# A change to a kernel

A Trainium2 kernel in raw Bass. Each change is traced through the code before it is run; then its result is given, and at the end why.

## The inputs

From the reference program:

~~~python
D_MODEL = 1024
BATCH = 1
SEQ = 256
DEPTH = 1
MEM_LEN = 256
CONV_CH = D_MODEL
CONV_K = 31
DIFF_HEADS = D_MODEL // 128
DIFF_HEAD_DIM = 64
DIFF_V_DIM = 2 * DIFF_HEAD_DIM
DIFF_WIDTH = DIFF_HEADS * DIFF_V_DIM
X_HEADS = 4
X_HEAD_DIM = D_MODEL // X_HEADS
X_WIDTH = X_HEADS * X_HEAD_DIM
N_BRANCH = 3
Q_BLOCK = 128
IN_SIZES = (
    2 * CONV_CH,
    CONV_CH,
    DIFF_WIDTH,
    DIFF_WIDTH,
    DIFF_WIDTH,
    DIFF_WIDTH,
    X_WIDTH,
    X_WIDTH,
    N_BRANCH * D_MODEL,
)
IN_COLS = sum(IN_SIZES)
IN_SPLITS = tuple(int(c) for c in np.cumsum(IN_SIZES)[:-1])
D_MIX = D_MODEL
SB_HEADS = 8
SB_HEAD_DIM = 64
D_SB = SB_HEADS * SB_HEAD_DIM
D_RG = D_MIX - D_SB
RG_BLOCKS = 8
RG_BLOCK_DIM = D_RG // RG_BLOCKS
CONV_WIDTH = 4
RG_C = 8.0
D_IN_PROJ = 3 * D_SB + 2 * D_RG
PEER_HEADS = 8
PEER_N_KEYS = 128
PEER_N_EXPERTS = PEER_N_KEYS * PEER_N_KEYS
PEER_D_KEY = 256
PEER_HALF = PEER_D_KEY // 2
PEER_TOPK = 16
TOKEN_CHUNK = 128
EPS = 1e-6
def setup_inputs(seed=0):
    out = dict(first_inputs(seed))
    for name, value in second_inputs(seed + 1).items():
        if name != "x":
            out[name + "_2"] = value
    return out
def setup_inputs(seed=0):
    import zlib
    import numpy as np
    out = dict(_drawn_inputs(seed))
    spreads = {}
    factors = {'mem_norm_g': 7.937,
     'conv_dw_b': 3.051,
     'conv_ln_g': 2.833,
     'conv_ln_b': 5.416,
     'diff_qn_g': 2.732,
     'diff_kn_g': 2.849,
     'lambda_q2': 200.0,
     'x_qn_g': 8.0,
     'x_kn_g': 8.0,
     'q_norm_2': 5.853,
     'k_norm_2': 5.684,
     'rg_b_a_2': 37.653,
     'rg_b_x_2': 23.326,
     'out_norm_sb_2': 12.649,
     'out_norm_rg_2': 13.187,
     'norm_ffn_2': 12.388,
     'lambda_q1': 3.922,
     'diff_subln_g': 3.641}
    for name, (base, spread) in spreads.items():
        noise = np.random.default_rng([zlib.crc32(name.encode()), seed]).standard_normal(out[name].shape)
        drawn = base * np.exp(spread * noise) if base else spread * noise
        out[name] = __import__('jax').numpy.asarray(drawn.astype(out[name].dtype))
    for name, factor in factors.items():
        out[name] = (out[name] * factor).astype(out[name].dtype)
    return out
~~~

## The kernel

This version passes the check below. Parts that the changes do not touch are left out, as marked.

~~~python
from contextlib import ExitStack
from functools import partial
from itertools import chain
import concourse.bass as bass
from concourse import mybir
P = 128
F32 = mybir.dt.float32
F32R = mybir.dt.float32r
U32 = mybir.dt.uint32
ALU = mybir.AluOpType
ACT = mybir.ActivationFunctionType
AX = mybir.AxisListType.X
LN = "natural_log"
LN_EXP, EXP_TANH = "natural_log_exp_and_others", "exp_and_others"
SQRT, GELU_TANH = "sqrt_and_others", "gelu_apprx_tanh_and_others"
T = 256
TT = T // P
D = 1024
KT = D // P
SLOT = 512
PIECE = 256
PIECES = SLOT // PIECE
# ... lines 23 to 36 left out
PEER_KEYS = 128
PEER_TOPK = 16
PEER_SIDES = 2 * PEER_HEADS
# ... lines 40 to 51 left out
VECTOR_AT = {}
# ... lines 53 to 63 left out
    def mark(self, kind, key=None, *others, by=1):
        value = self.values[kind] = self.values.get(kind, 0) + by
        for name in (("#" + kind, value), (kind, key), *others):
            self.names[name] = kind, value
        return self.sem(kind), by
# ... lines 69 to 73 left out
class Ring:
# ... lines 75 to 77 left out
    def take(self, use, place=None):
        i = self.n % len(self.buffers) if place is None else place
        self.n = i + 1
        self.place[use], self.prior[use], self.holder[i] = i, self.holder[i], use
        return self.buffers[i]
    def ap(self, use):
        return self.buffers[self.place[use]]
    def free(self, use):
        prior = self.prior[use]
        return None if prior is None else (self.name + " free", prior)
# ... lines 88 to 148 left out
    for p, (s, part) in enumerate(pieces):
        s.pieces.append(p)
    return slots, slot, pieces
def build(nc, known, x, mem, vectors, weights, rg_w_a, rg_w_x, norm_ffn, sub_keys_t, experts,
          out):
    with ExitStack() as ctx:
# ... lines 155 to 159 left out
        mark, now, at = marks.mark, marks.now, marks.at
# ... lines 161 to 172 left out
        ident, ones, ones64, later = (sb(n, [P]) for n in (
# ... lines 174 to 180 left out
            return [sb(f"{name}_{part}", [KT, columns], F32R, space) for part in ("hi", "lo")]
# ... lines 182 to 188 left out
        banks = Ring("bank", [psum(f"bank{i}", 512) for i in range(2)])
# ... lines 190 to 193 left out
        def tiles4(ap):
            return ap.rearrange("p (j t) -> p j t", j=4)
        def flat(ap):
            return ap.rearrange("p k t -> p (k t)")
        def v(name, i=0, n=1):
            first = VECTOR_AT[name][0]
# ... lines 200 to 214 left out
        inv_rms = {name: (cols(2 * TT).rearrange("p (h t) -> p h t", h=2), cols(TT))
# ... lines 216 to 234 left out
        y_tm, x_res, h3 = tm(big[3]), tm(big[5]), tm(big[3])
# ... lines 236 to 238 left out
        keys = big[7][:, :].rearrange("p (s n) -> p s n", s=PEER_SIDES)
# ... lines 240 to 249 left out
        SB_GROUPS = {"A": (0, (0, 1, 2, 3)), "B0": (1, (0, 1)), "B1": (1, (2, 3))}
        scores = {(t, i): half_of(flat(conv_acc[:, :, :]).rearrange("p (h n) -> p h n", h=16),
# ... lines 252 to 255 left out
        top_i = small[:, 32:64].bitcast(U32).rearrange("p (s k) -> p s k", s=2)
        top_f = small[:, 64:96].rearrange("p (s k) -> p s k", s=2)
# ... lines 258 to 260 left out
        place_f = [small[:, 192 + 16 * i:208 + 16 * i] for i in range(2)]
# ... lines 262 to 266 left out
        expert = [sel[:, t * 128:(t + 1) * 128].bitcast(U32) for t in range(TT)]
# ... lines 268 to 277 left out
        for use, place in (("x", 0), ("mem", 1), ("diff", 1), ("xg", 1), ("conv", 0), ("y", 1),
                           ("b2", 0), ("mix", 1), ("h3", 0)):
            pairs.take(use, place)
        for use in ("x sq0", "x sq1", "lambda", "th0", "th1", "mem sq0", "mem sq1", "q0", "k0",
                    "q1", "k1", "xq0", "xq1", "xk0", "xk1", "dn0", "dn1", "dg0", "dg1", "xg0",
                    "xg1", "mean", "var0", "var1", "rs", "z0", "z1", "cg0", "cg1", "xp0", "xp1",
                    "cp0", "cp1", "b2 sq0", "b2 sq1", "q2", "k2", "sbA", "sbB0", "mix rg",
                    "sbB1", "mix sA", "mix sB"):
            work.take(use)
        for use in (*(f"d{h}" for h in range(DIFF_HEADS)), *(f"x{h}" for h in range(X_HEADS))):
            probs.take(use)
            probs_t.take(use)
        HEAD_NORMS = {}
# ... lines 291 to 300 left out
        FIRST_UNDER = slot["pq1"].pieces[0]
# ... lines 302 to 310 left out
        RAW_FREE = {FIRST_UNDER + 4: ("rg out", None), FIRST_UNDER + 5: ("normed", "k2"),
                    FIRST_UNDER + 2: second_pair, FIRST_UNDER + 3: second_pair}
# ... lines 313 to 316 left out
        ROW_FREE = ([("xc", RG_TILES - 1), ("rg out", None), ("logits", "sbB1"), ("mixed", "sbB1")]
# ... lines 318 to 322 left out
        heads = [(t, h) for i in range(4) for t in range(TT) for h in (2 * i, 2 * i + 1)]
        picks = [(t, h * PEER_TOPK + j) for t, h in heads for j in range(PEER_TOPK)]
# ... lines 325 to 327 left out
        final_pick = {t: max(g for g in range(ALL_PICKS) if picks[g][0] == t) for t in range(TT)}
        for g in range(ALL_PICKS):
            UV.take(g)
        HALVED = (ALL_PICKS - 2, ALL_PICKS - 1)
        LAST = ALL_PICKS - 1
        final_sum = {t: max(g for g in range(LAST) if picks[g][0] == t) for t in range(TT)}
        half_rows = experts.rearrange("n (h d) -> (n h) d", h=2)
# ... lines 335 to 340 stand in the diff
        b2_scales, b2_inv = (work.ap("b2 sq1")[:, i * SLOT:i * SLOT + T] for i in range(2))
        b2_inv4 = b2_inv.unsqueeze(1).to_broadcast([P, 4, T])
        def pe(e):
            W = Reached(at)
            def products(s, part):
                unit = units.ap(s.name)
                in_hi, in_lo = pairs.ap(s.pair)
                p = s.pieces[part]
                for wait in W(("lo", p if p else "first half"),
# ... lines 350 to 357 left out
                for a, b in tiles:
                    if s.token_major:
                        k, here, to = (s.order[part * KT // PIECES + a], slice(b * P, (b + 1) * P),
                                       slice(b * SLOT, (b + 1) * SLOT))
                        hi_hi, hi_lo, lo_hi = (
                            (in_hi[:, k, here], w_hi[:, a, :]), (in_lo[:, k, here], w_hi[:, a, :]),
                            (in_hi[:, k, here], w_lo[:, a, :]))
                    else:
                        k, here, to = (s.order[b], slice(a * P, (a + 1) * P),
# ... lines 367 to 370 left out
                    first, final = k == s.order[0], k == s.order[-1]
                    for wait in W(("in_lo", s.pair, k), ("lo", p) if k >= KT // 2 else None):
# ... lines 373 to 391 left out
            def turn_half(pair, src, half, ready, place=None):
                name = f"{pair} turn{half}"
                unit = units.take(name, place)
                for bank in range(2):
                    for wait in W(*ready, units.free(name), ("ident", None)):
# ... lines 397 to 425 left out
            def head_turn(name):
                src, unit = tm_half(HEAD_NORMS[name][0]), units.take(name + " turn")
                for wait in W(("scaled heads", name), units.free(name + " turn")):
# ... lines 429 to 434 left out
                m.then_inc(*mark("turned heads", name))
# ... lines 436 to 456 left out
            def diff_turn(h):
                bank, p = banks.take(f"d{h} turn"), probs.ap(f"d{h}")
                for wait in W(("probs", f"d{h}"), banks.free(f"d{h} turn")):
# ... lines 460 to 515 left out
            def sb_logits(g, place):
                t, some = SB_GROUPS[g]
                unit = units.take(f"sb{g}", place)
                here = slice(t * P, (t + 1) * P)
# ... lines 520 to 551 left out
            def sb_values(g):
                t, some = SB_GROUPS[g]
                bank, lb = banks.take(f"sb{g} values"), sb_logs_at[g]
                for wait in W(("sb weights", g), ("values", "v2"), banks.free(f"sb{g} values")):
# ... lines 556 to 566 left out
            def rg_gate(i, place):
                unit = units.take(f"rg{i}", place)
                for wait in W(units.free(f"rg{i}"), *(("xc", j) for j in range(RG_TILES)),
# ... lines 570 to 574 left out
                m.then_inc(*mark("logits", f"rg{i}"))
            def spread_scales():
                bank = banks.take("b2 inv")
                for wait in W(("token scales", None), banks.free("b2 inv")):
# ... lines 579 to 581 left out
            def mix_sums(t):
# ... lines 583 to 589 left out
                for wait in W(("added up", "mix rg"), ("added up", name),
# ... lines 591 to 595 left out
            def by_tile(s, part, t, out, ready, first, final, done=()):
                in_hi, in_lo = pairs.ap(s.pair)
                here = slice(t * P, (t + 1) * P)
                w_hi, w_lo = (by_tokens(w) for w in split.ap(s.pieces[part]))
                for wait in W(("lo", s.pieces[part]), ready):
# ... lines 601 to 609 left out
            def mix_out(half, column, t, place=None):
# ... lines 611 to 616 left out
                ready = ("in_lo", "mix", "rg" if half == "rg" else "sA" if t == 0 else "sB")
# ... lines 618 to 622 left out
            def turn_tile(t, place):
                name = f"h3 turn{t}"
                unit = units.take(name, place)
                for wait in W(("x2", t), units.free(name), ("ident", None)):
                    e.wait_ge(*wait)
                for half in range(2):
                    for k in range(4 * half, 4 * half + 4):
                        m = e.transpose(unit[:, k * P:(k + 1) * P],
                                        x_res[:, t, k * P:(k + 1) * P], ident[:, :])
                    m.then_inc(*mark("turned", ("h3", t, half)))
            def first_queries(part, t):
                name = ("first queries", t)
                if part == 0:
                    banks.take(name)
                    for wait in W(banks.free(name)):
                        e.wait_ge(*wait)
# ... lines 639 to 662 stand in the diff
                    units.take(("y", t), t)
                unit = units.ap(("y", t))
                for wait in W(("diag", g), ("row", g) if g in HALVED else None,
                              units.free(("y", t)) if first else None):
                    e.wait_ge(*wait)
                for half in range(2):
                    m = e.matmul(unit[:, half * 512:(half + 1) * 512], diag_places[g % 12],
                                 UV.ap(g)[:, D + half * 512:D + (half + 1) * 512],
                                 start=first, stop=g == final_sum[t])
# ... lines 672 to 678 left out
            for n, s in enumerate(attention):
# ... lines 680 to 776 left out
        def act(e):
            W = Reached(at)
            held = [None]
            def table(*sets):
                if held[0] not in sets:
                    e.preload_act_table_set(sets[0])
                    held[0] = sets[0]
            def hi(p):
                if p < PIECES_ALL:
                    before_it = split.prior[p]
                    for wait in W(("loaded", p),
                                  None if before_it is None else ("piece", before_it)):
                        e.wait_ge(*wait)
                    e.copy(split.ap(p)[0][:, :, :], raw.ap(p)[:, :, :]).then_inc(*mark("hi", p))
# ... lines 791 to 816 left out
            def scale_tokens(name, dst, src):
                for half in range(2):
# ... lines 819 to 821 left out
                    e.activation(dst[:, 1, c], src[:, 1, c], ACT.Copy,
                                 scale=inv_rms[name][1][:, 1:2]).then_inc(
                        *mark("scaled_act", (name, half), ("scaled", name, half, 1)))
            def turn_input(pair, gain=None, ahead_of=(None, None), halves=range(2)):
                in_hi = pairs.ap(pair)[0]
                for half in halves:
# ... lines 828 to 830 left out
                    for bank in range(2):
# ... lines 832 to 840 left out
                        else:
                            for j in range(2):
                                to = (2 * bank + j) * T
                                e.activation(in_hi[:, k0 + j, :], unit[:, to:to + T], ACT.Copy,
                                             scale=v(gain, k0 + j)).then_inc(
# ... lines 846 to 896 left out
            def head_roots_by_tokens(name):
# ... lines 898 to 902 left out
                e.activation(head_rms, head_rms, ACT.Ln, bias=EPS6,
                             scale=1.0 / HEAD_NORMS[name][3]).then_inc(*mark("ln", name))
# ... lines 905 to 908 left out
            def head_gains(name):
# ... lines 910 to 913 left out
                for j in range(per_head):
                    a = e.activation(dst[:, j:4:per_head, :], unit[:, j:4:per_head, :], ACT.Copy,
                                     scale=gain[:, j:j + 1])
                a.then_inc(*mark("gained", name, ("normed", name),
                                ("unit free", name + " turn")))
            def log_mean(name, n, mean_over):
# ... lines 920 to 923 left out
                e.activation(sq[:, 0:n], unit[:, 0:n], ACT.Ln, bias=EPS6,
                             scale=1.0 / mean_over).then_inc(
# ... lines 926 to 960 left out
            def diff_exps(h):
                p, few = probs.ap(f"d{h}"), softmax_small[h % 2]
                table(LN_EXP, EXP_TANH)
                for wait in W(("tops", f"d{h}")):
# ... lines 965 to 971 left out
            def diff_turned(h):
                for wait in W(("probs_turned", f"d{h}"), probs_t.free(f"d{h}")):
                    e.wait_ge(*wait)
                e.copy(probs_t.ap(f"d{h}")[:, 0:384], banks.ap(f"d{h} turn")[:, 0:384]).then_inc(
                    *mark("probs_t", f"d{h}", ("bank free", f"d{h} turn")))
            def diff_attended(h):
                for wait in W(("mixed", f"d{h}")):
                    e.wait_ge(*wait)
                e.copy(q_cm[:, h, :], banks.ap(f"d{h} values")[:, 0:256]).then_inc(
# ... lines 981 to 986 left out
            def cross_exps(h):
# ... lines 988 to 990 left out
                for wait in W(("tops", f"x{h}")):
# ... lines 992 to 997 left out
            def cross_turned(h):
                for wait in W(("probs_turned", f"x{h}"), probs_t.free(f"x{h}")):
                    e.wait_ge(*wait)
                e.copy(probs_t.ap(f"x{h}")[:, :], banks.ap(f"x{h} turn")[:, :]).then_inc(
                    *mark("probs_t", f"x{h}", ("bank free", f"x{h} turn")))
            def cross_attended(h):
                for wait in W(("mixed", f"x{h}")):
                    e.wait_ge(*wait)
                e.copy(xq_cm[:, 2 * h:2 * h + 2, :],
                       banks.ap(f"x{h} values")[:, :].rearrange("p (j t) -> p j t", j=2)).then_inc(
                    *mark("attended", f"x{h}", ("bank free", f"x{h} values")))
            def half_tanh(name):
# ... lines 1010 to 1012 left out
                e.activation(work.ap(name)[:, :], units.ap(name)[:, :], ACT.Tanh,
                             scale=0.5).then_inc(*mark("tanh", name))
            def conv_silu(half):
# ... lines 1016 to 1018 left out
                e.activation(tiles4(work.ap(f"z{half}")[:, :]), half_of(conv_acc, half), ACT.Tanh,
                             scale=2.0).then_inc(*mark("tanh", f"z{half}"))
            def sb_logs(g):
# ... lines 1022 to 1027 left out
                e.activation(ln, ln, ACT.Exp, scale=-1.0).then_inc(*mark("act_step"))
# ... lines 1029 to 1036 left out
            def sb_attended(g):
                t, some = SB_GROUPS[g]
                here = slice(t * P, (t + 1) * P)
# ... lines 1040 to 1058 left out
            def mix_root(t):
# ... lines 1060 to 1064 left out
                e.activation(dst, src, ACT.Sqrt, bias=EPS6, scale=1.0 / D_SB).then_inc(
                    *mark("root", f"mix{t}", ("bank free", f"mix sums{t}")))
            def tile_squares(t):
                ss = inv_rms["h3"][1][:, t:t + 1]
                for wait in W(("x2", t), ("mixed", "sbB0"), ("const", None)):
                    e.wait_ge(*wait)
                e.activation(h3[:, t, :], x_res[:, t, :], ACT.Square, accum_out=ss).then_inc(
                    *mark("squares", ("h3", t)))
            def tile_root(t):
                ss = inv_rms["h3"][1][:, t:t + 1]
                table(SQRT)
                for wait in W(("squares", ("h3", t))):
                    e.wait_ge(*wait)
                e.activation(ss, ss, ACT.Sqrt, bias=EPS6, scale=1.0 / D).then_inc(
                    *mark("root", ("h3", t)))
            def turned_tile(t):
                here, unit = slice(t * P, (t + 1) * P), units.ap(f"h3 turn{t}")
                for half in range(2):
                    for wait in W(("turned", ("h3", t, half)), pairs.free("h3")):
                        e.wait_ge(*wait)
                    for k in range(4 * half, 4 * half + 4):
                        a = e.activation(pairs.ap("h3")[0][:, k, here], unit[:, k * P:(k + 1) * P],
# ... lines 1087 to 1121 stand in the diff
                for wait in W(("lowest", head)):
                    e.wait_ge(*wait)
                e.activation(weight[t][:, h * PEER_TOPK:(h + 1) * PEER_TOPK], best, ACT.Exp,
                             bias=lowest[t][:, h:h + 1],
                             accum_out=total[t][:, h:h + 1]).then_inc(*mark("pick_exps", head))
            def spread_value(g):
                t, n = picks[g]
                here = coef[t][:, n:n + 1]
                table(GELU_TANH)
                for wait in W(("dot", g)):
                    e.wait_ge(*wait)
                e.activation(here, here, ACT.Gelu_apprx_tanh).then_inc(*mark("gelu", g))
# ... lines 1134 to 1138 left out
                e.activation(diag_places[g % 12], ident[:, :], ACT.Copy, scale=here).then_inc(
# ... lines 1140 to 1142 left out
            table(SQRT)
# ... lines 1144 to 1147 left out
            for wait in W(("pool consts", None), ("ident", None)):
                e.wait_ge(*wait)
            e.copy(ident_r[:, :], ident[:, :])
            e.copy(mask_r[:, :], mask).then_inc(*mark("mask_r"))
# ... lines 1152 to 1158 left out
            e.activation(rg_u, rg_u, ACT.Exp, scale=-1.0).then_inc(*mark("lam_exp"))
            for s in slots[:4]:
                ahead(s)
                if s.name[:2] == "ub":
# ... lines 1163 to 1166 left out
                    e.activation(work.ap(f"th{i}")[:, :], units.ap(s.name)[:, :], ACT.Tanh,
                                 scale=0.5).then_inc(
# ... lines 1169 to 1173 left out
            for n, s in enumerate(attention):
# ... lines 1175 to 1195 left out
                else:
# ... lines 1197 to 1203 left out
                    e.activation(columns_of(merge[i // 2], i % 2), tm(units.ap(name)),
                                 ACT.Tanh, scale=0.5).then_inc(
# ... lines 1206 to 1237 left out
            e.activation(work.ap("mean")[:, 0:T], units.ap("mean")[:, 0:T], ACT.Copy,
                         scale=1.0 / D).then_inc(*mark("mean", None, ("unit free", "mean")))
# ... lines 1240 to 1251 left out
            e.activation(rs, units.ap("variance")[:, 0:T], ACT.Ln, bias=EPS5,
                         scale=1.0 / D).then_inc(*mark("ln", "rs", ("unit free", "variance")))
            for wait in W(("ln", "rs")):
                e.wait_ge(*wait)
            e.activation(rs, rs, ACT.Exp, scale=-0.5).then_inc(*mark("root", "rs"))
            table(EXP_TANH)
            hi(slot["cg0"].pieces[1] + 2)
            for half in range(2):
                for k in range(4 * half, 4 * half + 4):
                    for wait in W(("conv scaled", k)):
                        e.wait_ge(*wait)
                    e.activation(conv_acc[:, k, :], conv_acc[:, k, :], ACT.Identity,
                                 bias=v("conv_ln_b", k), scale=0.25).then_inc(
# ... lines 1265 to 1294 left out
            e.activation(inv_rms["b2"][1], inv_rms["b2"][1], ACT.Sqrt, bias=EPS6,
                         scale=1.0 / D).then_inc(*mark("root", "b2"))
            for wait in W(("inverse", "b2"), ("squares", "b2")):
                e.wait_ge(*wait)
            for t in range(TT):
                a = e.activation(b2_scales[:, t * P:(t + 1) * P], ident[:, :], ACT.Copy,
                                 scale=inv_rms["b2"][1][:, t:t + 1])
# ... lines 1302 to 1308 left out
            e.copy(b2_inv, banks.ap("b2 inv")[:, 0:T]).then_inc(
# ... lines 1310 to 1312 left out
            e.dma_start(keys, sub_keys_t).then_inc(*mark("load_keys", None, ("keys", None), by=16))
# ... lines 1314 to 1348 left out
            for wait in W(("slot", "v2"), ("inverse", "b2")):
                e.wait_ge(*wait)
            for t in range(TT):
                a = e.activation(v2_tm[:, t, :], tm(units.ap("v2"))[:, t, :], ACT.Copy,
                                 scale=inv_rms["b2"][1][:, t:t + 1])
# ... lines 1354 to 1358 left out
            hi(piece("w0", 1))
# ... lines 1360 to 1363 left out
            hi(piece("w1", 1))
# ... lines 1365 to 1372 left out
            hi(piece("pq0", 0))
            turned_tile(0)
            hi(piece("pq0", 1))
            tile_root(0)
            tile_squares(1)
            tile_root(1)
            first_queries_copy(0)
# ... lines 1380 to 1394 stand in the diff
                if i and i > 1 and at_pick == 1:
                    hi(piece(f"pq{i}", 0))
                if i and at_pick == 18:
                    hi(piece(f"pq{i}", 1))
                if i and at_pick == 36:
                    queries_copy(i)
                if i and at_pick == 38:
# ... lines 1402 to 1408 left out
        def dve(e):
# ... lines 1410 to 1412 left out
            def lo(p):
                if p < PIECES_ALL:
                    hi_part, lo_part = split.ap(p)
                    for wait in W(("hi", p)):
                        e.wait_ge(*wait)
                    e.tensor_tensor(lo_part[:, :, :], raw.ap(p)[:, :, :],
                                    hi_part[:, :, :].bitcast(F32), ALU.subtract).then_inc(
                        *mark("lo", p))
            def first_lo(half):
                k = slice(half * KT // 2, (half + 1) * KT // 2)
                hi_part, lo_part = split.ap(0)
                for wait in W(("hi", 0 if half else "first half")):
                    e.wait_ge(*wait)
                e.tensor_tensor(lo_part[:, k, :], w_raw[0][:, k, :], hi_part[:, k, :].bitcast(F32),
                                ALU.subtract).then_inc(*mark("lo", 0 if half else "first half"))
# ... lines 1428 to 1448 left out
            def inverse_rms(name, src, ready):
# ... lines 1450 to 1465 left out
                e.reciprocal(ss, ss).then_inc(*mark("inverse", name))
            def scale_tokens(name, dst, src):
                for half in range(2):
                    c = slice(half * SLOT, (half + 1) * SLOT)
                    for wait in W(("inverse", name)):
# ... lines 1471 to 1512 left out
            def tile_squares_b2(half):
# ... lines 1514 to 1516 left out
                e.tensor_tensor_reduce(
                    out=work.ap("b2 sq0")[:, c], in0=x_res[:, 0, c], in1=x_res[:, 0, c], scale=1.0,
                    scalar=0.0, op0=ALU.mult, op1=ALU.add,
                    accum_out=inv_rms["b2"][0][:, half, 0:1]).then_inc(
# ... lines 1521 to 1582 left out
                e.tensor_scalar(top, top, -1.0, None, ALU.mult).then_inc(*mark("tops", name))
# ... lines 1584 to 1614 left out
                e.tensor_scalar(top, top, -1.0, None, ALU.mult).then_inc(*mark("tops", name))
# ... lines 1616 to 1663 left out
            def branch(name, i, which):
                gates, part = columns_of(merge[which], i), columns_of(y_tm, i)
                unit = tm(units.ap(f"{name}{i}"))
                first = name == "dp"
# ... lines 1668 to 1708 left out
            def mix_inverse(t):
                here = mix_inv[:, 3:4] if t else mix_inv[:, 0:3]
                for wait in W(("root", f"mix{t}")):
                    e.wait_ge(*wait)
                e.reciprocal(here, here).then_inc(*mark("mix inverse", t))
            def add_out(half, t):
                name = f"{half}{t} out"
                by = (rg_inv if half == "rg" else sb_inv)[t]
                for wait in W(("out", half, t), ("mix inverse", t if half == "sb" else 0),
# ... lines 1718 to 1723 left out
            def turned_tile(t):
                in_hi, in_lo = pairs.ap("h3")
                here, name = slice(t * P, (t + 1) * P), f"h3 turn{t}"
                for half in range(2):
                    for wait in W(("in_hi", ("h3", t, half))):
                        e.wait_ge(*wait)
                    some = range(4 * half, 4 * half + 4)
# ... lines 1731 to 1735 left out
                    i.then_inc(*mark("in_lo", None, ("in_lo", "h3", (half, t)),
                                     *([("in_lo", "h3", k) for k in some] if t else []),
                                     *([("unit free", name)] if half else [])))
            def tile_inverse(t):
                ss = inv_rms["h3"][1][:, t:t + 1]
                for wait in W(("root", ("h3", t))):
                    e.wait_ge(*wait)
                e.reciprocal(ss, ss).then_inc(*mark("inverse", ("h3", t)))
            def normed_tile(t):
                for wait in W(("inverse", ("h3", t)), ("ffn gain", None)):
                    e.wait_ge(*wait)
                e.scalar_tensor_tensor(
                    out=h3[:, t, :], in0=x_res[:, t, :], scalar=inv_rms["h3"][1][:, t:t + 1],
                    in1=ffn_gain, op0=ALU.mult, op1=ALU.mult).then_inc(*mark("h3", t))
            def top(values, out_s, out_i, eights, *ready):
                for n in eights:
                    c = slice(8 * n, 8 * n + 8)
                    for wait in W(now("choose") if "choose" in marks.values else ("sq", "mix sB"), *ready):
                        e.wait_ge(*wait)
                    if n:
                        e.match_replace(values, out_s[:, 0:8], values, -3.0e38).then_inc(
                            *mark("choose"))
                        for wait in W(now("choose")):
                            e.wait_ge(*wait)
                    e.max(out_s[:, c], values).then_inc(*mark("choose"))
                    for wait in W(now("choose")):
                        e.wait_ge(*wait)
                    e.max_index(out_i[:, c], out_s[:, c], values).then_inc(*mark("choose"))
            def choose(head, eights=(0, 1)):
                t, h = heads[head]
                side_n = 8 * (eights[-1] + 1)
                some = slice(8 * eights[0], side_n)
                n = 8 * len(eights)
                sums = cand[:, 0:side_n * side_n]
# ... lines 1770 to 1785 stand in the diff
                for wait in W(now("choose")):
                    e.wait_ge(*wait)
                if eights[-1]:
                    e.tensor_scalar(lowest[t][:, h:h + 1], best[:, 0:1], -1.0, None,
                                    ALU.mult).then_inc(*mark("choose", None, ("lowest", head)))
                for side, (op, by) in enumerate((
                        (ALU.logical_shift_right, side_n.bit_length() - 1),
                        (ALU.bitwise_and, side_n - 1))):
                    e.tensor_scalar(part_i[side][:, some], pos[:, some], by, None, op).then_inc(
                        *mark("choose"))
                    for wait in W(now("choose")):
                        e.wait_ge(*wait)
                    e.tensor_copy(part_f[:, side, some], part_i[side][:, some]).then_inc(
                        *mark("choose"))
                yield
                for wait in W(now("choose")):
                    e.wait_ge(*wait)
                grid = [P, n, side_n]
                for side in range(2):
                    e.tensor_tensor(both[:, side],
                                    iota16[:, 0:side_n].unsqueeze(1).to_broadcast(grid),
                                    part_f[:, side, some].unsqueeze(2).to_broadcast(grid),
                                    ALU.is_equal).then_inc(*mark("choose"))
                    yield
                for wait in W(now("choose")):
                    e.wait_ge(*wait)
                for side in range(2):
                    e.tensor_tensor(both[:, side], both[:, side],
                                    top_f[:, side, 0:side_n].unsqueeze(1).to_broadcast(grid),
                                    ALU.mult).then_inc(*mark("choose"))
                    yield
                for wait in W(now("choose")):
                    e.wait_ge(*wait)
                for side in range(2):
                    e.tensor_reduce(place_f[side][:, some], both[:, side], AX, ALU.add).then_inc(
                        *mark("choose"))
                    yield
# ... lines 1823 to 1831 stand in the diff
                    n = len(HALVED)
                    e.scalar_tensor_tensor(out=row_f, in0=place_f[0][:, -n:],
                                           scalar=float(PEER_KEYS), in1=place_f[1][:, -n:],
                                           op0=ALU.mult, op1=ALU.add).then_inc(*mark("choose"))
                    for wait in W(now("choose")):
                        e.wait_ge(*wait)
                    e.scalar_tensor_tensor(out=half_row[0], in0=row_f, scalar=1.0, in1=row_f,
                                           op0=ALU.mult, op1=ALU.add)
                    e.scalar_tensor_tensor(out=half_row[1], in0=row_f, scalar=2.0,
                                           in1=ones[:, 0:n], op0=ALU.mult, op1=ALU.add).then_inc(
                        *mark("choose", None, ("half rows", None)))
                if eights[-1]:
                    for wait in W(("pick_exps", head)):
                        e.wait_ge(*wait)
                    e.reciprocal(total[t][:, h:h + 1], total[t][:, h:h + 1]).then_inc(
                        *mark("choose", None, ("chosen", head)))
            def dot_product(g):
                t, n = picks[g]
                row_u = UV.ap(g)[:, 0:D]
                for wait in W(("row u" if g in HALVED else "row", g), ("h3", t)):
# ... lines 1852 to 1855 left out
            def weigh(g):
                t, n = picks[g]
                h = n // PEER_TOPK
                here = coef[t][:, n:n + 1]
                for wait in W(("gelu", g), ("chosen", g // PEER_TOPK)):
# ... lines 1861 to 1940 left out
            s.then_inc(*mark("rg biases"))
            for s in slots[:4]:
                ahead(s)
                if s.name[:2] == "ub":
# ... lines 1945 to 1947 left out
                    e.scalar_tensor_tensor(
                        out=conv_in[:, 4 * i:4 * i + 4, CONV_K - 1:],
                        in0=tiles4(work.ap(f"th{i}")[:, :]), scalar=1.0,
                        in1=tiles4(units.ap(f"ua{i}")[:, :]), op0=ALU.add, op1=ALU.mult).then_inc(
# ... lines 1952 to 2061 left out
            e.reciprocal(ss, ss).then_inc(*mark("inverse", "b2"))
# ... lines 2063 to 2070 left out
            for k in range(RG_WIDTH):
                for j in range(RG_TILES):
                    tap, src = v("conv_w_2", j * RG_WIDTH + k), xr[:, j, k:k + T]
                    done = [("xc", j)] if k == RG_WIDTH - 1 else []
                    for wait in W(*([("rg tap", j, k - 1)] if k else
# ... lines 2076 to 2083 left out
                    s.then_inc(*mark("rg_tap", None, ("rg tap", j, k), *done))
# ... lines 2085 to 2128 left out
            lo(piece("w0", 1))
            mix_lo(0, sb_gain, slice(0, P), "sA")
            sb_suffix("B1")
            lo(piece("w1", 1))
            mix_inverse(0)
            mix_lo(0, sb_gain, slice(P, T), "sB")
            add_out("rg", 0)
            mix_inverse(1)
            add_out("sb", 0)
            add_out("rg", 1)
            lo(piece("pq0", 0))
            turned_tile(0)
            lo(piece("pq0", 1))
            add_out("sb", 1)
            tile_inverse(0)
            tile_inverse(1)
            for _ in choose(0, (0,)):
                pass
            normed_tile(0)
            turned_tile(1)
# ... lines 2149 to 2161 stand in the diff
                    add_values(0)
                i, at_pick = under(g)
                if g == 8:
                    normed_tile(1)
                if i and i > 1 and at_pick == 3:
                    lo(piece(f"pq{i}", 0))
                if i and at_pick == 19:
                    lo(piece(f"pq{i}", 1))
# ... lines 2170 to 2173 left out
        def pool(e):
# ... lines 2175 to 2195 left out
            def add_up(name, n):
                a = work.ap(name)
                for wait in W(("sq", name)):
                    e.wait_ge(*wait)
                e.tensor_tensor(a[:, 0:2 * n], a[:, 0:2 * n], a[:, 2 * n:4 * n],
                                ALU.add).then_inc(*mark("pool_step"))
                e.wait_ge(*at(now("pool_step"))[1:])
                e.tensor_tensor(a[:, 0:n], a[:, 0:n], a[:, n:2 * n], ALU.add).then_inc(
# ... lines 2204 to 2210 stand in the diff
                    out=UV.ap(g), out_offset=None, in_=experts,
                    in_offset=bass.IndirectOffsetOnAxis(ap=expert[t][:, n:n + 1], axis=0)
                    ).then_inc(*mark(f"gather{g % len(rows)}", None, ("row", g), by=16))
            def gather_half(g, half):
                i = HALVED.index(g)
                for wait in W(("half rows", None), UV.free(g)):
                    e.wait_ge(*wait)
# ... lines 2218 to 2222 left out
            e.memset(ident[:, :], 0.0).then_inc(*mark("pool_step"))
            e.wait_ge(*at(now("pool_step"))[1:])
            e.affine_select(out=ident[:, :], in_=ident[:, :], compare_op=ALU.not_equal, fill=1.0,
                            base=0, pattern=[[-1, P]], channel_multiplier=1).then_inc(
                *mark("ident"))
# ... lines 2228 to 2340 left out
~~~

## The check

Each version is built for the chip and then run in the instruction-level simulator with its race detector on. The run must end, and the outputs must be finite and agree with the reference within bounds. A version can fail by a data race, a semaphore race, a deadlock, NaN or inf, wrong values, a read of memory that it has not written, or a refusal by the build. The simulator fills memory that was never written with NaN and refuses most reads of bytes that still belong to an earlier tile. The race detector takes semaphore waits and drains, with what follows from them, as order. Queue order serves between TensorE's matmuls and transposes, except in the row-tile case below; on another engine it does not order a compute instruction's write after an earlier compute instruction's read, whatever the distance. It also counts as data races, when nothing orders them, two engines on one PSUM bank and 32-partition quadrant, reads included; two matmuls from different row tiles of one tiling mode into one bank and quadrant; and two Pool instructions in which different Q7 cores both read or both write the same 16 partitions, the cores being counted from each operand's start partition. A wait on an engine's compute instruction covers its earlier compute instructions. Most reads of SBUF or PSUM bytes last written under another tensor's name are refused, padding included.

## Change 1, to the kernel above

~~~diff
--- before.py
+++ after.py
@@ -335,6 +335,8 @@
         queries, queries_free = tiles4(work_one[:, :]), ("work free", work.holder[1])
         choose_at = {0: 1, 8: 2, 20: 3,
                      **{PEER_TOPK * (head - 2) + 6: head for head in range(4, len(heads))}}
+        def parts_of(i, t):
+            return (slice(0, 2), slice(2, 4)) if (i, t) == (0, 0) else (slice(0, 4),)
         def under(g):
             i = g // GROUP + 1
             return (i, g % GROUP) if i < 4 else (None, None)
@@ -639,24 +641,28 @@
                 by_tile(slot["pq0"], part, t, banks.ap(name)[:, :], ("in_lo", "h3", (part, t)),
                         part == 0, part == 1, [("slot", ("pq0", t))] if part else ())
             def turn_queries(t):
-                bank = banks.take(("turn queries", t))
-                for wait in W(("queries_tm", t), banks.free(("turn queries", t)), ("ident", None)):
-                    e.wait_ge(*wait)
-                for j in range(4):
-                    m = e.transpose(bank[:, j * P:(j + 1) * P], queries[:, j, t * P:(t + 1) * P],
-                                    ident[:, :])
-                m.then_inc(*mark("queries_turned", t))
+                for n, part in enumerate(parts_of(0, t)):
+                    bank = banks.take(("turn queries", t, n))
+                    for wait in W(("queries_tm", (t, n)), banks.free(("turn queries", t, n)),
+                                  ("ident", None)):
+                        e.wait_ge(*wait)
+                    for j in range(part.start, part.stop):
+                        m = e.transpose(bank[:, j * P:(j + 1) * P],
+                                        queries[:, j, t * P:(t + 1) * P], ident[:, :])
+                    m.then_inc(*mark("queries_turned", (t, n)))
             def score(i, tiles=range(TT)):
                 for t in tiles:
-                    bank = banks.take(("score", i, t))
-                    for wait in W(("queries", (i, t)), ("keys", None),
-                                  banks.free(("score", i, t))):
-                        e.wait_ge(*wait)
-                    for j in range(4):
-                        m = e.matmul(bank[:, j * P:(j + 1) * P],
-                                     queries[:, j, t * P:(t + 1) * P], keys[:, 4 * i + j, :],
-                                     start=True, stop=True)
-                    m.then_inc(*mark("side_scores", (i, t), *([("scored", i)] if t else [])))
+                    for n, part in enumerate(parts_of(i, t)):
+                        bank = banks.take(("score", i, t, n))
+                        for wait in W(("queries", (i, t, n)), ("keys", None),
+                                      banks.free(("score", i, t, n))):
+                            e.wait_ge(*wait)
+                        for j in range(part.start, part.stop):
+                            m = e.matmul(bank[:, j * P:(j + 1) * P],
+                                         queries[:, j, t * P:(t + 1) * P], keys[:, 4 * i + j, :],
+                                         start=True, stop=True)
+                        m.then_inc(*mark("side_scores", (i, t, n),
+                                         *([("scored", i)] if t else [])))
             def add_value(g):
                 t, first = picks[g][0], g == first_pick[picks[g][0]]
                 if first:
@@ -1087,35 +1093,39 @@
                                          ACT.Copy, scale=ffn_gain_cm[:, k:k + 1])
                     a.then_inc(*mark("in_hi", ("h3", t, half)))
             def first_queries_copy(t):
-                here = queries[:, :, t * P:(t + 1) * P]
                 for wait in W(("slot", ("pq0", t)), queries_free):
                     e.wait_ge(*wait)
-                e.copy(here, tiles4(banks.ap(("first queries", t))[:, :])).then_inc(
-                    *mark("queries_tm", t, ("bank free", ("first queries", t))))
+                for n, part in enumerate(parts_of(0, t)):
+                    e.copy(queries[:, part, t * P:(t + 1) * P],
+                           tiles4(banks.ap(("first queries", t))[:, :])[:, part, :]).then_inc(
+                        *mark("queries_tm", (t, n),
+                              *([("bank free", ("first queries", t))] if part.stop == 4 else [])))
             def turned_queries_copy(t):
-                here = queries[:, :, t * P:(t + 1) * P]
-                for wait in W(("queries_turned", t)):
-                    e.wait_ge(*wait)
-                e.copy(here, tiles4(banks.ap(("turn queries", t))[:, :])).then_inc(
-                    *mark("queries", (0, t), ("bank free", ("turn queries", t))))
+                for n, part in enumerate(parts_of(0, t)):
+                    for wait in W(("queries_turned", (t, n))):
+                        e.wait_ge(*wait)
+                    e.copy(queries[:, part, t * P:(t + 1) * P],
+                           tiles4(banks.ap(("turn queries", t, n))[:, :])[:, part, :]).then_inc(
+                        *mark("queries", (0, t, n), ("bank free", ("turn queries", t, n))))
             def score_copies(i, tiles=range(TT)):
                 for t in tiles:
-                    for wait in W(("side_scores", (i, t)), ("inverse", ("h3", t)),
-                                  ("rg out", None) if i == 0 else ("h3", 1),
-                                  ("chosen", heads.index((t, 2 * i - 3))) if i >= 2 else None):
-                        e.wait_ge(*wait)
-                    e.activation(scores[t, i],
-                                 banks.ap(("score", i, t))[:, :].rearrange(
-                                     "p (s n) -> p s n", s=4), ACT.Copy,
-                                 scale=inv_rms["h3"][1][:, t:t + 1]).then_inc(
-                        *mark("side_ready", (i, t), ("bank free", ("score", i, t))))
+                    for n, part in enumerate(parts_of(i, t)):
+                        for wait in W(("side_scores", (i, t, n)), ("inverse", ("h3", t)),
+                                      ("rg out", None) if i == 0 else ("h3", 1),
+                                      ("chosen", heads.index((t, 2 * i - 3))) if i >= 2 else None):
+                            e.wait_ge(*wait)
+                        e.activation(scores[t, i][:, part, :],
+                                     banks.ap(("score", i, t, n))[:, :].rearrange(
+                                         "p (s n) -> p s n", s=4)[:, part, :], ACT.Copy,
+                                     scale=inv_rms["h3"][1][:, t:t + 1]).then_inc(
+                            *mark("side_ready", (i, t, n), ("bank free", ("score", i, t, n))))
             def queries_copy(i):
                 for t in range(TT):
                     c = slice(t * P, (t + 1) * P)
                     for wait in W(("slot", f"pq{i}"), ("scored", i - 1)):
                         e.wait_ge(*wait)
                     e.copy(queries[:, :, c], tiles4(units.ap(f"pq{i}")[:, :])[:, :, c]).then_inc(
-                        *mark("queries", (i, t), *([("unit free", f"pq{i}")] if t else [])))
+                        *mark("queries", (i, t, 0), *([("unit free", f"pq{i}")] if t else [])))
             def choose_exp(head):
                 t, h = heads[head]
                 table(EXP_TANH, LN_EXP)
@@ -1380,15 +1390,16 @@
             turned_queries_copy(0)
             score_copies(0, [0])
             turned_tile(1)
+            choose_exp(0)
+            table(GELU_TANH)
             first_queries_copy(1)
             turned_queries_copy(1)
-            choose_exp(0)
             score_copies(0, [1])
-            hi(FIRST_UNDER)
-            table(GELU_TANH)
             exp_at = {5: 1, **{g + 9: head for g, head in choose_at.items() if g}}
             for g in range(ALL_PICKS):
                 spread_value(g)
+                if g == 0:
+                    hi(FIRST_UNDER)
                 if g in exp_at:
                     choose_exp(exp_at[g])
                 i, at_pick = under(g)
@@ -1770,16 +1781,26 @@
                 both = onehot[:, :, 0:n, 0:side_n]
                 for side in range(2):
                     top(scores[t, h // 2][:, 2 * (h % 2) + side, :], top_s[:, side, :],
-                        top_i[:, side, :], eights, ("side_ready", (h // 2, t)))
+                        top_i[:, side, :], eights,
+                        ("side_ready", (h // 2, t, h % 2 if (h // 2, t) == (0, 0) else 0)))
                     yield
                 for wait in W(now("choose")):
                     e.wait_ge(*wait)
-                e.tensor_copy(top_f[:, :, some], top_i[:, :, some]).then_inc(*mark("choose"))
+                e.tensor_copy(top_f[:, :, some], top_i[:, :, some]).then_inc(
+                    *mark("choose", None, ("tops", head)))
                 grid = [P, side_n, side_n]
                 e.tensor_tensor(sums.rearrange("p (i j) -> p i j", i=side_n),
                                 top_s[:, 0, 0:side_n].unsqueeze(2).to_broadcast(grid),
                                 top_s[:, 1, 0:side_n].unsqueeze(1).to_broadcast(grid),
                                 ALU.add).then_inc(*mark("choose"))
+                first_alone = head == 0 and eights == (0,)
+                if first_alone:
+                    for wait in W(("tops", head)):
+                        e.wait_ge(*wait)
+                    e.scalar_tensor_tensor(out=expert[t][:, 0:1], in0=top_f[:, 0, 0:1],
+                                           scalar=float(PEER_KEYS), in1=top_f[:, 1, 0:1],
+                                           op0=ALU.mult, op1=ALU.add).then_inc(
+                        *mark("choose", None, ("picked first", head)))
                 yield
                 top(sums, best, pos, eights)
                 yield
@@ -1823,9 +1844,10 @@
                 for wait in W(now("choose")):
                     e.wait_ge(*wait)
                 first = h * PEER_TOPK
-                e.scalar_tensor_tensor(out=expert[t][:, first + some.start:first + some.stop],
-                                       in0=place_f[0][:, some], scalar=float(PEER_KEYS),
-                                       in1=place_f[1][:, some], op0=ALU.mult, op1=ALU.add
+                left = slice(1, some.stop) if first_alone else some
+                e.scalar_tensor_tensor(out=expert[t][:, first + left.start:first + left.stop],
+                                       in0=place_f[0][:, left], scalar=float(PEER_KEYS),
+                                       in1=place_f[1][:, left], op0=ALU.mult, op1=ALU.add
                                        ).then_inc(*mark("choose", None, *(
                                            ("picked", head, n) for n in eights)))
                 if head == len(heads) - 1:
@@ -2149,13 +2171,14 @@
             for _ in choose(0, (1,)):
                 pass
             dot_product(0)
-            lo(FIRST_UNDER)
             for g in range(ALL_PICKS):
                 if g in choose_at:
                     steps = choose(choose_at[g])
                 if g < LAST and g != LAST - 3:
                     dot_product(g + 1)
                 weigh(g)
+                if g == 1:
+                    lo(FIRST_UNDER)
                 if g == LAST - 3:
                     dot_product(g + 1)
                 if g == final_pick[0] + 4:
@@ -2204,7 +2227,8 @@
                     *mark("added up", name))
             def gather(g):
                 t, n = picks[g]
-                for wait in W(("picked", g // PEER_TOPK, g % PEER_TOPK // 8),
+                for wait in W(("picked", g // PEER_TOPK, g % PEER_TOPK // 8) if g else
+                              ("picked first", 0),
                               UV.free(g) if g >= len(rows) else ROW_FREE[g]):
                     e.wait_ge(*wait)
                 e.indirect_dma_start(
~~~

### Trace

1. The diff, in order.
- `parts_of` is new: two parts for `(0, 0)`, otherwise one.
- PE: `turn_queries` and `score` take one bank per part; the names `queries_tm`, `queries_turned`, `queries`, `side_scores` gain an index `n`.
- ACT: `first_queries_copy`, `turned_queries_copy` and `score_copies` are split likewise; `queries_copy` marks `(i, t, 0)`.
- ACT order: `choose_exp(0)` and the gelu table move ahead of `first_queries_copy(1)`, and `hi(FIRST_UNDER)` moves after `spread_value(0)`.
- DVE `choose`: the `side_ready` key changes, `("tops", head)` is a new name, expert column 0 is written early under `("picked first", 0)`, and the later write starts at column 1.
- DVE: `lo(FIRST_UNDER)` moves after `weigh(1)`.
- Pool: `gather(0)` waits on `("picked first", 0)`.

2. Do two banks suffice for the split? Let "first queries" 0 hold bank B. Turn part 0 takes A and part 1 takes B. Part 1 waits for `("bank free", ("first queries", 0))`, marked by the copy with `part.stop == 4`. Score part 0 then takes A, freed by turned copy 0, and score part 1 takes B, freed by turned copy 1. Four takes replace two, so later parity is unchanged. DVE's `turned_tile(1)` follows `choose(0, (0,))`, which needs the first scores. Therefore `first_queries(..., 1)` cannot sit ahead of `score(0, [0])` in a working PE order. No bank cycle results.

3. Do the in-place query writes race? Turned copy 0 writes `queries[:, 0:2, 0:128]` after `queries_turned (0, 0)`, which covers the transposes of j=0,1. Transposes j=2,3 read other columns. Score part 0 reads j=0,1 after `("queries", (0, 0, 0))`; score part 1 waits for index 1. In PSUM, ACT reads columns 0:256 of A and 256:512 of B, exactly those written. Each score matmul uses `start=True` with no accumulation, so the zero-region clearing described in the Trainium skill's PSUM page harms no data. This closes.

4. Are the renamed keys complete? For t=1 and for i≥1, `parts_of` gives one part and n=0, matching `queries_copy`'s `(i, t, 0)`. Head 0 reads sides 0,1 under `side_ready (0, 0, 0)`; head 1 reads sides 2,3 under `(0, 0, 1)`. Head 0's `match_replace` touches sides 0,1 and ACT's part 1 writes 2,3: disjoint bytes.

5. Does moving `choose_exp(0)` ahead make a cycle? It waits for `("lowest", 0)`, marked in `choose(0, (1,))`. Before that, DVE needs ACT's `turned_tile(1)`, which still precedes it. Nothing there needs `first_queries_copy(1)`. DVE's `pick_exps` wait is then served. The move itself adds no cycle.

6. Do the moved `hi` and `lo` cross? ACT runs spread 0, `hi`, then spread 1. DVE runs weigh 0, dot 2, weigh 1, `lo`. The `hi` needs the load and the prior piece; `lo` needs `hi`. Weigh 1 needs gelu 1, issued after `hi`. No printed edge from either returns to `lo`. The loads' queue and the later ROW_FREE lines are left out.

7. Is the early expert value right? Both `top_s` lists descend, so the largest sum is pair (0, 0), and `max_index` would give position 0. Row = 128*top_f[0,0] + top_f[1,0], the same number as before. The later write covers columns 1..7, then `choose(0, (1,))` covers 8..15; gather 0 reads only column 0. The operands are SBUF [P,1] slices in the form already used by the wider instruction. The bytes and the value are sound.

8. Is the wait before that write resolvable? The order is:
`e.tensor_copy(top_f[:, :, some], top_i[:, :, some]).then_inc(*mark("choose", None, ("tops", head)))`, then the sum, then, for `first_alone`, `for wait in W(("tops", head))`.
The copy is marked under the name on every call of `choose`, with no condition on `eights`. Head 0 is chosen by two calls: `choose(0, (0,))` and `choose(0, (1,))`. Thus `("tops", 0)` is marked twice. `mark` does `self.names[name] = kind, value`, a plain overwrite without refusal.

9. Counting the `choose` semaphore from 0 in the first call:
- `top` for side 0 with n=0: max → 1, max_index → 2.
- Side 1: 3, 4.
- The `top_f` copy: 5, named `("tops", 0)`.
- The sum: 6.
- Early expert: 7.
- `top(sums)`: 8, 9.
- Shift, copy, mask, copy: 10 to 13.
- Two compares: 14, 15. Two multiplies: 16, 17. Two reductions: 18, 19.
- Expert 1..7: 20.

The second call, with n=1, marks replace, max and max_index for each side: 21 to 26. Its `top_f` copy is 27, again named `("tops", 0)`. The table ends with 27 for that name.

10. Which value does the wait use, 5 or 27? `build(nc, known, ...)` receives a table. PE waits name things ACT and DVE mark (`("lo", p)`, `("queries", ...)`), while DVE waits name ACT's marks and ACT's name DVE's (`("lowest", head)`). No build order of the engines puts every mark ahead of its wait, so names must resolve from a completed earlier table, which is what `known` is for. A completed table holds only the last mark, 27. The body of `at` is left out; a lookup preferring the current build's names would give 5 and close this.

11. Do the other names show the same reliance? Self-waits inside `choose` use `now("choose")`, whose `#choose` names carry the value and are unique. `("picked", head, n)` is distinct per eight; `lowest` and `chosen` are marked only under `if eights[-1]`; `("picked first", head)` only under `first_alone`. Only `("tops", head)` repeats and is also waited on between its two marks. Other heads run one call, and their `tops` is never waited on.

12. Following value 27: when DVE reaches the wait it has issued increments only to 6. Increments 7 to 27 are DVE's own and lie behind the wait in the same queue. DVE stops. The early expert write, gather 0, `turned_tile(1)` and everything later never run; PE and ACT stop waiting for DVE.

13. Weighing. Splits, banks, moved pieces and the early row index all close. The duplicated `("tops", 0)` would stop DVE on every schedule if `at` reads the finished table, which the cross-engine forward references point to. The remaining doubt is the unprinted body of `at`. The forecast is a hang in the first `choose(0, (0,))`.

Verdict before the run: it deadlocks (chance of passing: 21 in 100).

### Result

The version passed the check. It also gave the right result on a Trainium2 chip.

## Why change 1 passed

A near version failed with a data race:

~~~text
PsumBankConflict: PSUM bank conflict (core 0): Activation READ(bank1) and the earlier PE WRITE(bank1) both use PSUM bank 7, partitions 0-31, and nothing orders them: the earlier instruction is PE instruction #3107 and engine Activation is only synchronized with PE instructions through #3105.
Prior Instruction I-3436 :  PE Matmult out=[dt.float32@bank1_set+384:[[512, 128], [1, 128]]] in=[dt.float32@ident_set:[[128, 128], [1, 128]], dt.float32@work_one_set+768:[[1024, 128], [1, 128]]] start_tensor_calc=True stop_tensor_calc=True is_transpose=True tile_size=(128, 128) tile_position=(0, 0)  update:S[queries_turned]++1
[cut]
~~~

From that version to this one:

~~~diff
--- before.py
+++ after.py
@@ -642,7 +642,7 @@
                         part == 0, part == 1, [("slot", ("pq0", t))] if part else ())
             def turn_queries(t):
-                bank = banks.take(("turn queries", t))
                 for n, part in enumerate(parts_of(0, t)):
-                    for wait in W(("queries_tm", (t, n)), banks.free(("turn queries", t)),
+                    bank = banks.take(("turn queries", t, n))
+                    for wait in W(("queries_tm", (t, n)), banks.free(("turn queries", t, n)),
                                   ("ident", None)):
                         e.wait_ge(*wait)
@@ -653,8 +653,8 @@
             def score(i, tiles=range(TT)):
                 for t in tiles:
-                    bank = banks.take(("score", i, t))
                     for n, part in enumerate(parts_of(i, t)):
+                        bank = banks.take(("score", i, t, n))
                         for wait in W(("queries", (i, t, n)), ("keys", None),
-                                      banks.free(("score", i, t))):
+                                      banks.free(("score", i, t, n))):
                             e.wait_ge(*wait)
                         for j in range(part.start, part.stop):
@@ -1106,7 +1106,6 @@
                         e.wait_ge(*wait)
                     e.copy(queries[:, part, t * P:(t + 1) * P],
-                           tiles4(banks.ap(("turn queries", t))[:, :])[:, part, :]).then_inc(
-                        *mark("queries", (0, t, n),
-                              *([("bank free", ("turn queries", t))] if part.stop == 4 else [])))
+                           tiles4(banks.ap(("turn queries", t, n))[:, :])[:, part, :]).then_inc(
+                        *mark("queries", (0, t, n), ("bank free", ("turn queries", t, n))))
             def score_copies(i, tiles=range(TT)):
                 for t in tiles:
@@ -1117,9 +1116,8 @@
                             e.wait_ge(*wait)
                         e.activation(scores[t, i][:, part, :],
-                                     banks.ap(("score", i, t))[:, :].rearrange(
+                                     banks.ap(("score", i, t, n))[:, :].rearrange(
                                          "p (s n) -> p s n", s=4)[:, part, :], ACT.Copy,
                                      scale=inv_rms["h3"][1][:, t:t + 1]).then_inc(
-                            *mark("side_ready", (i, t, n),
-                                  *([("bank free", ("score", i, t))] if part.stop == 4 else [])))
+                            *mark("side_ready", (i, t, n), ("bank free", ("score", i, t, n))))
             def queries_copy(i):
                 for t in range(TT):
~~~

The risky place is the split of tile 0's queries, where PE fills part 1 while ACT copies part 0. In the near version both parts shared one bank. Its message names an Activation READ and a PE WRITE on bank 7. The write is the transpose at `bank1_set+384`, which is j=3, from `work_one_set+768`. ACT was synchronized with PE only through #3105, likely the end of part 0, and the write is #3107. The columns were disjoint, but the message and the Trainium skill's PSUM page count bank and quadrant, not bytes.

Here `bank = banks.take(("turn queries", t, n))` stands inside the part loop. With two banks, part 0 and part 1 get different ones. Part 1 reuses a bank only after `banks.free(("turn queries", t, n))`. If that is the bank of the first queries, the free mark is set only at `part.stop == 4`. Each turned copy marks `("bank free", ("turn queries", t, n))`, which the score parts wait for. `score` takes its banks the same way, so ACT copies one score part while PE writes the other bank.

The early expert column also holds. DVE waits on `("tops", head)` before reading `top_f`, and gather 0 waits on `("picked first", 0)`. The pass shows that the wait was satisfiable where it stood. Its resolving to 5 is the likely reading.

The trace in hindsight. Step 10 went wrong. From forward references between engines it concluded that "names must resolve from a completed earlier table", giving 27 for `("tops", 0)`. Forward references need an earlier table only for names not yet marked. They do not show that it overrides a name just marked. `mark` stores `self.names[name] = kind, value` at once, and the copy's mark stands before the wait, with only the sum between them. `top` also consults the running state with `"choose" in marks.values`. The printed code therefore offered 5, and nothing printed required 27. Step 12 followed that assumption to a stop and step 13 made it the forecast, though it named the unprinted body of `at` as a doubt; the run refutes the stop. The counts 5, 20 and 27 in step 9 are right as counts of increments.

Step 3 was incomplete. It noted the separate banks A and B, but closed on exact columns and `start=True`. Those facts were equally true in the near version that raced. The deciding point was that ACT's read and PE's next write never share a bank. Step 2's reuse order supports this, but neither step stated the collision rule.

To carry over. When a PSUM handoff is split so that one engine reads part 0 while another writes part 1, check that the parts lie in different banks or quadrants and that the next write of each is ordered after its reads; disjoint columns are not enough. A name marked twice proves a hang only if printed code shows that the wait takes the later value.
